# A change to a kernel

A Trainium2 kernel in raw Bass. Each change is traced through the code before it is run; then its result is given, and at the end why.

## The inputs

From the reference program:

~~~python
D_MODEL = 1024
BATCH = 1
SEQ = 512
DEPTH = 2
N_MIXERS = 2
N_GLA_LAYERS = (DEPTH + 1) // 2
N_SWA_LAYERS = DEPTH // 2
GLA_HEADS = 4
GLA_DK = D_MODEL // 2
GLA_DV = D_MODEL
GLA_HK = GLA_DK // GLA_HEADS
GLA_HV = GLA_DV // GLA_HEADS
GLA_GATE_RANK = 16
GLA_GATE_NORMALIZER = 16.0
GLA_CHUNK = 64
GLA_IN = 2 * GLA_DK + 2 * GLA_DV + GLA_GATE_RANK
SWA_HEAD_DIM = 64
SWA_Q_HEADS = D_MODEL // SWA_HEAD_DIM
SWA_GROUP = 8
SWA_KV_HEADS = SWA_Q_HEADS // SWA_GROUP
SWA_WINDOW = 128
SWA_BLOCK = SWA_WINDOW
SWA_IN = (SWA_Q_HEADS + 2 * SWA_KV_HEADS) * SWA_HEAD_DIM
D_FF = 4 * D_MODEL
NORM_EPS = 1e-6
POOL_WINDOWS = (2, 4, 8, 16)
POOL_GROUP = D_MODEL // 8
POOL_WIDTH = POOL_GROUP * len(POOL_WINDOWS)
SSM_D_INNER = D_MODEL
SSM_HEAD_DIM = 64
SSM_HEADS = SSM_D_INNER // SSM_HEAD_DIM
SSM_GROUPS = 2
SSM_STATE = 128
SSM_CONV = 4
SSM_CHUNK = 128
SSM_CONV_DIM = SSM_D_INNER + 2 * SSM_GROUPS * SSM_STATE
EVEN_IN = POOL_WIDTH + SSM_D_INNER + SSM_CONV_DIM + SSM_HEADS
def setup_inputs(seed=0):
    out = dict(first_inputs(seed))
    for name, value in second_inputs(seed + 1).items():
        if name != "x":
            out[name + "_2"] = value
    return out
def setup_inputs(seed=0):
    import zlib
    import numpy as np
    out = dict(_drawn_inputs(seed))
    spreads = {}
    factors = {'gla_b_gate_up': 8.0,
     'swa_sinks': 7.274,
     'pool_scale_2': 3.714,
     'conv_b_2': 8.0,
     'd_skip_2': 8.0,
     'ssm_norm_w_2': 4.522,
     'q_norm_w_2': 8.0,
     'kv_norm_w_2': 5.023,
     'fgate_b_2': 29.944}
    for name, (base, spread) in spreads.items():
        noise = np.random.default_rng([zlib.crc32(name.encode()), seed]).standard_normal(out[name].shape)
        drawn = base * np.exp(spread * noise) if base else spread * noise
        out[name] = __import__('jax').numpy.asarray(drawn.astype(out[name].dtype))
    for name, factor in factors.items():
        out[name] = (out[name] * factor).astype(out[name].dtype)
    return out
~~~

## The kernel

This version passes the check below. Parts that the changes do not touch are left out, as marked.

~~~python
import itertools
from contextlib import ExitStack
from dataclasses import dataclass
import numpy as np
import concourse.bass as bass
from concourse import mybir
F32 = mybir.dt.float32
F32R = mybir.dt.float32r
U32 = mybir.dt.uint32
BF16 = mybir.dt.bfloat16
ALU = mybir.AluOpType
ACT = mybir.ActivationFunctionType
AX = mybir.AxisListType.X
P = 128
T = 512
NT = 4
D = 1024
# ... lines 18 to 24 left out
C_ID, C_PW, C_TRIB, C_TRI, C_ONE, C_NEGM, C_SWA = 0, 128, 144, 272, 400, 528, 656
NCONST = 912
V_MIXPRE, V_MLPPRE, V_BQ, V_BK, V_PSC, V_CW, V_CB, V_SN, V_QN, V_KN = 0, 16, 32, 40, 42, 46, 94, 106, 114, 118
NV = 120
# ... lines 29 to 61 left out
        self.sem, self.n, self.at = sem, 0, {}
    def tick(self, *key, by=1):
        self.n += by
        if key:
            self.at[key] = self.n
        return by
# ... lines 68 to 72 left out
    def wait_ge(self, sig, *key):
        value = sig.n if not key else sig.at[key] if self.counted else sig.at.get(key, 0)
        if self.passed.get(sig, 0) < value:
            self.passed[sig] = value
            self.e.wait_ge(sig.sem, value)
# ... lines 78 to 83 left out
def program(nc, d, out):
    with ExitStack() as ctx:
# ... lines 86 to 89 left out
        def sb(name, shape, dt=F32):
            n = int(np.prod(shape[1:])) * 4
            t = at(name, base[0], shape, dt)
            base[0] += (n + 31) // 32 * 32
            return t
# ... lines 95 to 98 left out
        AH = sb("AH", [P, 8, T], F32R)
        al_off = base[0]
        AL = sb("AL", [P, 8, T], F32R)
        WH = sb("WH", [P, NS, RW], F32R)
        WL = sb("WL", [P, NS, RW], F32R)
        WS = sb("WS", [P, NS, RW])
        CK = sb("CK", [P, NCONST])
        VC = sb("VC", [P, NV])
        ROWS = sb("ROWS", [P, NR_])
        ST = sb("ST", [P, 256])
        JUNK = sb("JUNK", [P, D])
        SM = sb("SM", [P, 3, 4, 8])
        NSINK = sb("NSINK", [P, 16])
        MB = sb("MB", [P, 7 * P], BF16)
        PAIR = sb("PAIR", [96, 16], F32R)
        gb_off = base[0]
        GB = sb("GB", [P, 3, D])
        gb_end = base[0]
        X = sb("X", [P, NT, D])
        y_off = base[0]
        Y = sb("Y", [P, NT, D])
        tb_off = base[0]
        TB = sb("TB", [P, 2, D])
        assert base[0] <= end, base[0] - end
        PS = [ctx.enter_context(nc.psum_tensor(f"PS{i}", [P, 512], F32)) for i in range(8)]
# ... lines 124 to 134 left out
        TRI = CK[:, C_TRI:C_TRI + P]
        ONES = CK[:, C_ONE:C_ONE + P]
        NEGM = CK[:, C_NEGM:C_NEGM + P]
# ... lines 138 to 164 left out
        eXS = take("XS", [P, NT, D])
        eBC = take("BC", [P, 4, T])
        eBT = take("BT", [P, NT, 256])
        eCV = take("CV", [P, 4, T])
        eCB = take("CB", [P, 2, NT, P])
# ... lines 170 to 175 left out
        eAR = take("AR", [96, T], F32R)
        take = region("eg_", gb_off, gb_end)
        eACC0 = take("ACC0", [P, NT, T])
        eDF = take("DF", [P, 2, T])
        eACC1 = TB[:, :, :].rearrange("p a (b n) -> p (a b) n", b=2)
        eST = JUNK[:, :].rearrange("p (g n) -> p g n", g=2)
        eL = at("e_L", ah_off, [P, 3, NT, P])
        eM = at("e_M", ah_off + 3 * NT * P * 4, [P, 3, NT, P])
# ... lines 184 to 200 left out
        mm = Sig(ctx.enter_context(nc.semaphore("matmul_done")))
        sc = Sig(ctx.enter_context(nc.semaphore("scalar_done")))
        ve = Sig(ctx.enter_context(nc.semaphore("vector_done")))
        po = Sig(ctx.enter_context(nc.semaphore("pool_done")))
# ... lines 205 to 207 left out
        ld = {n: Sig(ctx.enter_context(nc.semaphore("ld_" + n))) for n in (
# ... lines 209 to 212 left out
        BA, BB = [0, 1, 2, 3], [4, 5, 6, 7]
        AHL = [(AH[:, k, :], AL[:, k, :]) for k in range(8)]
# ... lines 215 to 217 left out
        def cols(w, c0, n):
            return lambda kc: [(0, n, w[kc * P:(kc + 1) * P, c0:c0 + n])]
# ... lines 220 to 223 left out
        def stc(k, t):
            return ST[:, 96 + 4 * k + t:97 + 4 * k + t]
# ... lines 226 to 259 left out
        def weight_lo(e, w, i):
# ... lines 261 to 270 left out
        def weight_steps(put, e, w, name, nk, k0=0):
            for kc in range(k0, nk):
                put(e, w, first[name] + kc + NS)
                yield kc
        def gemm(e, w, name, kind, src, nk, xs, banks, ready, held, mw=P, head=None, tail=0, one_bank=False):
# ... lines 276 to 279 left out
            def one(kc, m, weight, x, cs=slice(0, T), start=False, stop=False):
                s, n, b = (i0 + kc) % NS, width(i0 + kc), banks[m]
                if kind == "F":
                    return e.matmul(PS[b][0:mw, cs], weight[:, s, m * mw:(m + 1) * mw], x[:, cs], start=start, stop=stop,
                                    skip_group_check=head is not None)
                c = m * n if one_bank else 0
                return e.matmul(PS[b][:, c:c + n], x[:, m * P:(m + 1) * P], weight[:, s, 0:n], start=start, stop=stop,
                                skip_group_check=head is not None or one_bank)
# ... lines 288 to 338 left out
                        q.then_inc(mm.sem, mm.tick("done", name, m))
# ... lines 340 to 354 left out
                        q.then_inc(mm.sem, mm.tick("done", name, m))
# ... lines 356 to 359 left out
        def narrow(e, w, name, src, b, xs, ready, held):
            if name not in first:
                first[name] = i = len(stream)
                rows = src[:, :].rearrange("(k p) c -> p k c", p=P)
# ... lines 364 to 376 left out
            q.then_inc(mm.sem, mm.tick("done", name, 0))
            mm.name("used", i)
        def run(steps):
            for _ in steps:
                pass
# ... lines 382 to 425 left out
        def feats(name):
            return lambda kc, half, rest=True: [(ve, "feat", name, half, kc) if rest else (sc, "feat", name, half, kc // 2)]
# ... lines 428 to 441 left out
        def pe_rms_close(e, w, name, wsrc, nk, xs, ready, held, evict="sum", head=None):
# ... lines 443 to 687 left out
                        e.activation(HH[:, j, :], HT[:, k, :], ACT.Square).then_inc(sc.sem, sc.tick("square", name, half, j))
# ... lines 689 to 835 left out
        def g_slot_free(h, k):
            j = g_slot(h, k)
            for h0 in range(h - 1, -1, -1):
                for k0 in range(3):
                    if g_slot(h0, k0) == j:
                        return [(po, "qdec", h0), (ve, "kinv", h0), (ve, "kend", h0)][k0]
            return (ve, "vecs")
# ... lines 843 to 866 stand in the diff
                held[gA[h]] = (ve, "q", h)
            narrow(e, w, "gla.r", gw, gB[0], AHL, feats("n0"), held)
            held[gB[0]] = (ve, "rank")
            def gate_in(t):
                b = gA[t]
# ... lines 872 to 878 left out
            for kc in gemm(e, w, "gla.k", "F", cols(gw, 512, 512), 8, AHL, gC, feats("n0"), held):
# ... lines 880 to 884 left out
            def decays(h):
# ... lines 886 to 888 left out
                w.wait_ge(ld["const"], 0)
# ... lines 890 to 934 left out
            def outputs(t):
                k = t % 2
                for h in range(4):
# ... lines 938 to 941 left out
                    q = e.matmul(PS[b][:, oc], gAT[:, k, h, :], Y[:, t, h * 256:(h + 1) * 256], start=True, stop=t == 0,
                                 skip_group_check=True)
                    if t:
                        w.wait_ge(ve, "state", t - 1, 3)
                        q = e.matmul(PS[b][:, oc], gQX[:, h, t, 0:P], gS[:, h, :], start=False, stop=True,
                                     skip_group_check=True)
# ... lines 948 to 975 left out
        def act_gla(e, w):
# ... lines 977 to 999 left out
            e.activation(MB[:, 2 * P:3 * P], IDENT, ACT.Copy).then_inc(sc.sem, sc.tick("masks"))
# ... lines 1001 to 1009 left out
            for kc in weight_steps(weight_hi, e, w, "gla.k", 8):
# ... lines 1011 to 1014 left out
                elif kc == 5:
                    for t in range(NT):
                        w.wait_ge(sc, "abs", t)
                        e.activation(gLN[:, t, :], gLN[:, t, :], ACT.Exp, scale=-1.0).then_inc(sc.sem, sc.tick("exp", t))
                elif kc == 6:
                    for t in range(NT):
                        w.wait_ge(sc, "exp", t)
                        e.activation(gLN[:, t, :], gLN[:, t, :], ACT.Ln, bias=1.0).then_inc(sc.sem, sc.tick("ln", t))
            for h in range(4):
                w.wait_ge(mm, "done", "gla.k", h)
                e.activation(gK[:, h, :], PS[gC[h]][:, :], ACT.Copy).then_inc(sc.sem, sc.tick("k", h))
            def decays(h):
# ... lines 1027 to 1029 left out
                e.activation(gE[j[0]], PS[b][:, :], ACT.Exp, scale=1.0 / 16).then_inc(sc.sem, sc.tick("dec", h))
                w.wait_ge(*g_slot_free(h, 1))
                e.activation(gE[j[1]], PS[b][:, :], ACT.Exp, scale=-1.0 / 16).then_inc(sc.sem, sc.tick("inv", h))
                w.wait_ge(ve, "last", h)
                e.activation(gBL[:, 1, h, :], gBL[:, 0, h, :], ACT.Exp, scale=1.0 / 16).then_inc(sc.sem, sc.tick("chunkdec", h))
                w.wait_ge(ve, "tocome", h)
                e.activation(gE[j[2]], gE[j[2]], ACT.Exp, scale=1.0 / 16).then_inc(sc.sem, sc.tick("end", h))
# ... lines 1037 to 1039 left out
            def values(cg, banks):
                for t in range(NT):
                    w.wait_ge(mm, "done", f"gla.v{cg}", t)
                    e.activation(Y[:, t, cg * 512:(cg + 1) * 512], PS[banks[t]][:, :], ACT.Copy).then_inc(
# ... lines 1044 to 1047 left out
            def squares(t):
                w.wait_ge(mm, "gout", t)
                for h in range(4):
                    w.wait_ge(sc)
                    e.activation(JUNK[:, 0:256], PS[gOUT[h]][:, (h % 2) * 256:(h % 2) * 256 + 256], ACT.Square,
                                 accum_out=ST[:, 80 + h:81 + h]).then_inc(sc.sem, sc.tick("gsq", t))
# ... lines 1054 to 1057 left out
            for kc in weight_steps(weight_hi, e, w, "gla.g0", 7):
                if kc in (2, 6):
                    squares(kc // 4)
# ... lines 1061 to 1063 left out
            for kc in weight_steps(weight_hi, e, w, "gla.g1", 6):
                if kc in (2, 5):
                    squares(2 + kc // 4)
            for t in range(NT):
                gate(t, 1)
            run(weight_steps(weight_hi, e, w, "gla.g1", 8, 6))
            act_feat(e, w, "gla.o", 0, gD, None, [(mm, "done", "gla.g1", 3)])
# ... lines 1071 to 1078 stand in the diff
            dve_norm_mid(e, w, "n0", 0)
            w.wait_ge(ve, "sq1")
            e.tensor_scalar(stc(2, 1), stc(0, 1), 1.0 / D, 1e-6, ALU.mult, ALU.add).then_inc(ve.sem, ve.tick("ms1"))
            w.wait_ge(sc, "sq", "n0", 1)
            w.wait_ge(ve, "ms1")
            e.scalar_tensor_tensor(stc(6, 1), stc(5, 1), 1.0 / D, stc(2, 1), ALU.mult, ALU.add).then_inc(
# ... lines 1085 to 1090 stand in the diff
                dve_norm_out(e, w, "n0", t)
            dve_feat(e, w, "n0", 0, BA, V_MIXPRE, [], range(2, 4))
            dve_feat(e, w, "n0", 1, BA, V_MIXPRE, [])
            e.tensor_tensor(PAIR[:, :], CK[0:96, C_ID:C_ID + 16], CK[0:96, C_ID + 32:C_ID + 48], ALU.add).then_inc(
                ve.sem, ve.tick("pair"))
            w.wait_ge(ld["rows"], 0)
# ... lines 1097 to 1119 left out
            for h in range(4):
# ... lines 1121 to 1141 left out
                e.tensor_tensor(ka, gKX[:, h, :, 64:128], dec[:, :, 1:2].broadcast_to((P, NT, 64)), ALU.mult).then_inc(
# ... lines 1143 to 1281 left out
        def pe_attention(e, w, A, held, steps):
            n, name = A.n, A.name
            for u in steps:
# ... lines 1285 to 1318 left out
                if 0 <= v < n:
# ... lines 1320 to 1329 left out
                    for i in range(0, H, per):
                        for kb in range(nk):
                            for par in range(2):
                                o = PS[b][64 * par:64 * par + 64, (c + i) * P:(c + i + per) * P]
                                q = e.matmul(o.rearrange("p (h n) -> p h n", h=per), G.v(2 * (c + i) + par, kb),
                                             p4[par][:, i:i + per, kb, :], start=kb == 0, stop=kb == nk - 1,
                                             skip_group_check=True)
# ... lines 1337 to 1339 left out
        def act_attention(e, w, A, steps):
            n, name = A.n, A.name
            for u in steps:
                G = A.ends(u - 4)
# ... lines 1344 to 1361 left out
                if u < n:
                    G, c, H = A.pairs[u]
                    W, gs, b = G.W, G.i % 3, A.sb + 2 * (u % 2)
                    for par in range(2):
# ... lines 1366 to 1369 left out
                        for i in range(H):
                            h = 2 * (c + i) + par
                            e.activation(S[:, i * W:(i + 1) * W], PS[b + par][:, i * W:(i + 1) * W], ACT.Exp,
                                         bias=SM[:, gs, 1, h:h + 1], scale=G.scale,
                                         accum_out=SM[:, gs, 2, h:h + 1]).then_inc(sc.sem, sc.tick("exp", name, u, par))
# ... lines 1375 to 1377 left out
        def dve_attention(e, w, A, steps):
            n, name = A.n, A.name
            for u in steps:
# ... lines 1381 to 1422 left out
                G = A.ends(u - 4)
# ... lines 1424 to 1477 left out
        def act_swa(e, w):
            act_feat(e, w, "mlp0", 1, BA, V_MIXPRE + 8, [])
            w.wait_ge(ve, "vecs")
            def q_out(g, ms=range(4)):
                for m in ms:
                    c = 4 * g + m
                    w.wait_ge(mm, "done", f"swa.q{g}", m)
                    for z in range(2):
                        r = slice(64 * z, 64 * z + 64)
                        e.activation(sQ[r, 2 * c + z, :], PS[(BB, BA)[g][m]][r, :], ACT.Identity,
                                     bias=VC[r, V_BQ + c:V_BQ + c + 1]).then_inc(sc.sem, sc.tick("swa.q", c))
# ... lines 1489 to 1551 left out
        def act_log1p(e, w, name, z, t1, u, ln):
# ... lines 1553 to 1555 left out
            e.activation(t1, t1, ACT.Exp, scale=-1.0).then_inc(sc.sem, sc.tick(name, "exp"))
# ... lines 1557 to 1572 left out
        ew = d["even_w_in_2"][0]
        eA, eB = BB, BA
        eX0 = eA[1:] + eA[:1]
        DTF = [eDT[:, j, :] for j in range(10)]
        DT = [a.rearrange("p (t e) -> p t e", t=NT) for a in DTF]
        U = TB[:, :, :].rearrange("p a (b n) -> p (a b) n", b=2)
        ACC = [eACC0, eACC1]
        EXS = [(ePH[:, k, :], ePL[:, k, :]) for k in range(4)] + AHL
        CONV_PART = ["ev.x0", "ev.x1", "ev.bc"]
        def conv_bank(c):
            return (eX0, eB, eB)[c // 4][c % 4]
        def heads(ap):
            return ap.rearrange("p (e v) -> p e v", v=64)
        def per_head(j, t, g):
            return DT[j][:, t, 8 * g:8 * g + 8].rearrange("p (e o) -> p e o", o=1).broadcast_to((P, 8, 64))
        def xe_buf(t, g):
# ... lines 1589 to 1594 stand in the diff
            run(gemm(e, w, "ev.u", "T", cols(ew, 0, 512), 8, AHL, eA, feats("mlp1"), held,
                     head=lambda: pe_feat(e, w, "mlp1", x_tile, lambda t: (ve, "x", "mlp1", t), 1, BA, held)))
            for t in range(NT):
                held[eA[t]] = (ve, "u", t)
            def pool_mean(g):
                b, gs = eA[g], slice(g * P, (g + 1) * P)
                w.wait_ge(*held[b])
                w.wait_ge(ld["bands"], 0)
# ... lines 1603 to 1609 left out
            def pool_mix(g):
                b = eA[g]
                w.wait_ge(ve, "mean", g)
                e.matmul(PS[b][:, :], ePW[:, g, :], eDF[:, g % 2, :], start=True, stop=True).then_inc(
                    mm.sem, mm.tick("mix", g))
# ... lines 1615 to 1667 left out
            def xs_tokens(c):
# ... lines 1669 to 1673 left out
                q.then_inc(mm.sem, mm.tick("xs", c))
# ... lines 1675 to 1687 left out
            def decay_rows():
                b = eA[3]
                w.wait_ge(*held[b])
                w.wait_ge(ve, "acs")
                for t in range(NT):
                    q = e.transpose(PS[b][0:16, t * P:(t + 1) * P], DT[2][:, t, :], IDENT)
                q.then_inc(mm.sem, mm.tick("rows"))
                held[b] = (ve, "rows")
            def products(g):
                b = eA[g]
                w.wait_ge(*held[b])
                w.wait_ge(sc, "silu", 11)
                for t in range(NT):
                    ts = slice(t * P, (t + 1) * P)
# ... lines 1702 to 1715 stand in the diff
                w.wait_ge(ve, "bt", 1)
                w.wait_ge(po, "xe", g, t)
                e.matmul(PS[b][:, :], eBT[:, t, g * P:(g + 1) * P], xe_buf(t, g), start=True, stop=True).then_inc(
                    mm.sem, mm.tick("state_in", g, t))
                held[b] = (ve, "st", g, t)
            def state_out(t, g):
# ... lines 1722 to 1764 stand in the diff
                                  held, BB, BA):
                if kc == 3:
                    ssm_feat(0)
                    ssm_feat(1)
            pe_feat(e, w, "ev.out", x_tile, lambda t: (ve, "x", "ev.out", t), 0, BA, held)
        def act_even(e, w):
            w.wait_ge(mm, "done", "mlp1.1", 3)
            load(e, "bands", (eBAND[:, :, :].rearrange("p a b -> p (a b)"), d["k_band"]),
                 (ePW[:, :, :], d["pool_w_2"][0].rearrange("g c d -> c g d")))
            act_feat(e, w, "mlp1", 1, BA, None, [])
            run(weight_steps(weight_hi, e, w, "ev.u", 8))
            def pool_mix(g):
                w.wait_ge(mm, "mix", g)
                e.activation(ePH[:, g, :], PS[eA[g]][:, :], ACT.Copy, scale=vcol(V_PSC + g)).then_inc(
                    sc.sem, sc.tick("mix", g))
# ... lines 1780 to 1783 left out
            def taps(c):
# ... lines 1785 to 1787 left out
                elif c < 8:
                    w.wait_ge(mm, "xs", c - 4)
                e.activation(eCV[:, c % 4, :], PS[conv_bank(c)][:, :], ACT.Identity, bias=vcol(V_CB + c),
                             scale=vcol(V_CW + 36 + c)).then_inc(sc.sem, sc.tick("tap", c))
            def silu(c):
                acc = eCV[:, c % 4, :]
                w.wait_ge(ve, "conv", c)
                e.activation(eBC[:, c - 8, :] if c >= 8 else acc, acc, ACT.Silu).then_inc(sc.sem, sc.tick("silu", c))
# ... lines 1796 to 1799 left out
            e.activation(eAR[:, :], CK[0:96, 0:T], ACT.Copy, scale=0.0).then_inc(sc.sem, sc.tick("rows0"))
            for kc in weight_steps(weight_hi, e, w, "ev.x0", 8):
# ... lines 1802 to 1809 left out
                elif kc == 3:
                    act_log1p(e, w, "softplus", DTF[0], DTF[1], DTF[2], DTF[4])
                    e.activation(ST[:, 140:156], ROWS[:, R_ALOG:R_ALOG + 16], ACT.Exp).then_inc(sc.sem, sc.tick("a"))
                elif kc == 7:
                    w.wait_ge(ve, "acs")
                    e.activation(DTF[3], DTF[2], ACT.Exp).then_inc(sc.sem, sc.tick("e3"))
                    w.wait_ge(ve, "tocome")
                    e.activation(DTF[4], DTF[4], ACT.Exp).then_inc(sc.sem, sc.tick("e4"))
                    w.wait_ge(ve, "total")
                    e.activation(DTF[5], DTF[5], ACT.Exp).then_inc(sc.sem, sc.tick("e5"))
            for g in range(2):
                for kc in weight_steps(weight_hi, e, w, ("ev.x1", "ev.z0")[g], 8):
# ... lines 1822 to 1824 left out
                        silu(4 * g + kc - 1)
            def z_cols(cg, banks):
                for t in range(NT):
                    w.wait_ge(mm, "done", f"ev.z{cg}", t)
                    w.wait_ge(ve, "x", "mlp1", t)
# ... lines 1830 to 1836 stand in the diff
                    e.activation(eAR[0:16, :], PS[eA[3]][0:16, :], ACT.Copy).then_inc(sc.sem, sc.tick("rows"))
                elif kc == 3:
                    for g in range(2):
# ... lines 1840 to 1864 stand in the diff
                        act_feat(e, w, "ssm", half, eB, V_SN, [(mm, "y", 15)])
                    w.wait_ge(ve, "yn", 3)
                    load(e, "ln_mix0", (GB[:, 0, :], row(d["ln_mix_g_2"][0], D)), (GB[:, 1, :], row(d["ln_mix_b_2"][0], D)))
        def dve_even(e, w):
            for t in range(NT):
                e.tensor_copy(MB[:, (3 + t) * P:(4 + t) * P], NEGM).then_inc(ve.sem, ve.tick("negm"))
            dve_feat(e, w, "mlp1", 1, BA, None, [])
            for t in range(NT):
                w.wait_ge(mm, "done", "ev.u", t)
                e.tensor_copy(U[:, t, :], PS[eA[t]][:, :]).then_inc(ve.sem, ve.tick("u", t))
            def pool_mean(g):
                w.wait_ge(mm, "mean", g)
                if g > 1:
                    w.wait_ge(mm, "mix", g - 2)
                e.tensor_copy(eDF[:, g % 2, :], PS[eA[g]][:, :]).then_inc(ve.sem, ve.tick("mean", g))
            def pool_mix(g):
                w.wait_ge(sc, "mix", g)
                e.scalar_tensor_tensor(ePL[:, g, :], PS[eA[g]][:, :], vcol(V_PSC + g), ePH[:, g, :].bitcast(F32), ALU.mult,
                                       ALU.subtract).then_inc(ve.sem, ve.tick("mix", g))
# ... lines 1884 to 1898 left out
            w.wait_ge(mm, "done", "ev.dt", 0)
            e.tensor_copy(eAT[:, :], PS[eA[0]][0:48, :]).then_inc(ve.sem, ve.tick("dtrow"))
# ... lines 1901 to 1913 left out
            for g in range(2):
                w.wait_ge(mm, "bt", g)
                e.tensor_copy(eBT[:, :, g * P:(g + 1) * P], PS[eB[1 + g]][:, :].rearrange("p (t n) -> p t n", t=NT)).then_inc(
                    ve.sem, ve.tick("bt", g))
            w.wait_ge(mm, "acs")
            e.tensor_copy(DTF[2], PS[eB[3]][:, 0:64]).then_inc(ve.sem, ve.tick("acs"))
            w.wait_ge(ve, "acs")
            e.tensor_tensor(DTF[4], PS[eB[3]][:, 64:128], DTF[2], ALU.subtract).then_inc(ve.sem, ve.tick("tocome"))
            e.tensor_copy(DTF[5], PS[eB[3]][:, 64:128]).then_inc(ve.sem, ve.tick("total"))
            e.tensor_scalar(DTF[6], DTF[2], -1.0, None, ALU.mult).then_inc(ve.sem, ve.tick("na"))
            def xs_tokens(c):
                g, cs, p4 = c // 4, slice(c * P, (c + 1) * P), PS[conv_bank(c)][:, :].rearrange("p (t e v) -> p t e v", t=NT, v=64)
                def pair(ap):
                    return ap.rearrange("p t (e v) -> p t e v", v=64)
                dt = DT[0][:, :, 2 * c:2 * c + 2].rearrange("p t (e o) -> p t e o", o=1).broadcast_to((P, NT, 2, 64))
                dsk = ROWS[:, R_DSK + 2 * c:R_DSK + 2 * c + 2].rearrange("p (o e i) -> p o e i", o=1, i=1).broadcast_to(
                    (P, NT, 2, 64))
                w.wait_ge(mm, "xs", c)
                e.tensor_tensor(pair(eXS[:, :, cs]), p4, dt, ALU.mult).then_inc(ve.sem, ve.tick("xs", c))
                e.tensor_tensor(pair(ACC[g][:, :, (c % 4) * P:(c % 4 + 1) * P]), p4, dsk, ALU.mult).then_inc(
                    ve.sem, ve.tick("skip", c))
            for g in range(2):
                for m in range(4):
                    taps(4 * g + m)
                for m in range(4):
                    xs_tokens(4 * g + m)
            w.wait_ge(sc, "rows")
            e.tensor_tensor(eAR[32:48, :], PS[eA[3]][0:16, :], eAR[0:16, :].bitcast(F32), ALU.subtract).then_inc(
                ve.sem, ve.tick("rows"))
# ... lines 1943 to 1952 stand in the diff
                w.wait_ge(mm, "done", "ev.z1", 3)
                if t > 1:
                    w.wait_ge(ve, "acc", g, t - 1)
                e.tensor_tensor(heads(eTM[:, g, :]), heads(PS[eA[1]][:, :]), per_head(3, t, g), ALU.mult).then_inc(
                    ve.sem, ve.tick("scaled", g, t))
                w.wait_ge(ve, "scaled", g, t)
                w.wait_ge(ve, "skip", 4 * g + 3)
                e.tensor_tensor(ACC[g][:, t, :], ACC[g][:, t, :], eTM[:, g, :], ALU.add).then_inc(
                    ve.sem, ve.tick("acc", g, t))
            def add(g, t):
                w.wait_ge(mm, "y", 8 * g + 7)
                w.wait_ge(*acc_in(g, t))
                e.tensor_tensor(ACC[g][:, t, :], PS[eB[t]][:, :], ACC[g][:, t, :], ALU.add).then_inc(
                    ve.sem, ve.tick("y", g, t))
            def gate(t):
                w.wait_ge(ve, "y", 1, t)
# ... lines 1969 to 1990 stand in the diff
            add(1, 0)
            gate(0)
            add(1, 1)
            gate(1)
            add(1, 2)
            add(1, 3)
            for t in range(NT):
                w.wait_ge(sc, "ysq", 1, t)
                e.tensor_scalar(stc(2, t), stc(0, t), 1.0 / D, 1e-6, ALU.mult, ALU.add).then_inc(ve.sem, ve.tick())
                w.wait_ge(ve)
                e.scalar_tensor_tensor(stc(3, t), stc(1, t), 1.0 / D, stc(2, t), ALU.mult, ALU.add).then_inc(
                    ve.sem, ve.tick("yms", t))
                w.wait_ge(po, "yrstd", t)
                e.tensor_scalar(Y[:, t, :], Y[:, t, :], stc(4, t), None, ALU.mult).then_inc(ve.sem, ve.tick("yn", t))
            for half in range(2):
                dve_feat(e, w, "ssm", half, eB, V_SN, [(mm, "y", 15)])
            dve_ln_close(e, w, "ev.out", BB, BA, ALPHA, GB[:, 0, :], GB[:, 1, :], (ld["ln_mix0"], 0),
                         [(mm, "done", "ev.out.1", 3)])
        def pool_even(e, w):
            for part in ("ev.u", "ev.bc"):
                run(weight_steps(weight_lo, e, w, part, 8))
            run(weight_steps(weight_lo, e, w, "ev.dt", 1))
            for part in ("ev.x0", "ev.x1", "ev.z0"):
                run(weight_steps(weight_lo, e, w, part, 8))
            def decayed(t, g):
                w.wait_ge(ve, "xs", 4 * g + 3)
                w.wait_ge(sc, "e4")
# ... lines 2018 to 2031 stand in the diff
                w.wait_ge(sc, "z", t, g)
# ... lines 2033 to 2043 stand in the diff
                w.wait_ge(ve, "yms", t)
                e.tensor_tensor(stc(4, t), stc(3, t), CK[:, C_PW:C_PW + 1], ALU.pow).then_inc(po.sem, po.tick("yrstd", t))
            pool_ln_close(e, w, "ev.out", 12)
        ow, wuq, wukv = d["odd_w_in_2"][0], d["w_uq_2"][0], d["w_ukv_2"][0]
        oB1, oB2 = BA, BB
# ... lines 2049 to 2051 left out
        KR = TB[0:96, 1, 0:512]
        KT = TB[0:96, 0, 512:1024]
        COS, SIN, PERM = oROPE[:, 0:T], oROPE[:, T:2 * T], oROPE[:, 2 * T:2 * T + P]
        S5 = [ST[:, 160 + 32 * j:192 + 32 * j] for j in range(3)]
        def causal_group(fox, t):
# ... lines 2057 to 2060 left out
            def gate(e, w, o, h):
                w.wait_ge(ve, "frow")
                e.matmul(o, PAIR[:, h:h + 1].broadcast_to((96, P)), oFR[:, 0:W], start=False, stop=False,
                         skip_group_check=True)
            def mla_score(e, w, o, h, first):
                w.wait_ge(ve, "mk", 3)
                w.wait_ge(ld["key_rope"], 0)
# ... lines 2068 to 2077 left out
        def pe_odd(e, w, held):
# ... lines 2079 to 2093 left out
            def rotate(x, n, b, *key):
                if held.get(b):
                    w.wait_ge(*held[b])
                w.wait_ge(ld["rope"], 0)
# ... lines 2098 to 2341 left out
            pe_feat(e, w, "mlp1", x_tile, lambda t: (ve, "x", "mlp1", t), 0, BA, held)
# ... lines 2343 to 2430 left out
def kernel(**inputs):
# ... lines 2432 to 2442 left out
    vecs = [inputs["ln_mix_pre"], inputs["ln_mlp_pre"], bi[:1024], k0, k0, k1, k1, inputs["pool_scale_2"],
            inputs["conv_w_2"], inputs["conv_b_2"], inputs["ssm_norm_w_2"], inputs["q_norm_w_2"],
            inputs["kv_norm_w_2"]]
    rows = [inputs["gla_b_gate_up"], inputs["gla_g_norm"], bi[1152:1280], inputs["swa_sinks"], inputs["dt_bias_2"],
# ... lines 2447 to 2456 left out
~~~

## The check

Each version is built for the chip and then run in the instruction-level simulator with its race detector on. The run must end, and the outputs must be finite and agree with the reference within bounds. A version can fail by a data race, a semaphore race, a deadlock, NaN or inf, wrong values, a read of memory that it has not written, or a refusal by the build. The simulator fills memory that was never written with NaN and refuses most reads of bytes that still belong to an earlier tile.

## Change 1, to the kernel above

~~~diff
--- before.py
+++ after.py
@@ -843,24 +843,24 @@
         def pe_gla(e, w, held):
             def first_half():
                 for t in range(2):
+                    w.wait_ge(ld["ident"], 0)
                     w.wait_ge(ve, "hn", "n0", t)
                     for j in range(4):
-                        if held.get(BA[j]):
-                            w.wait_ge(*held[BA[j]])
                         for c in range(2):
                             q = e.transpose(PS[BA[j]][:, (2 * c + t) * P:(2 * c + t + 1) * P], y_tile(t, 2 * j + c), IDENT)
                         if t:
                             q.then_inc(mm.sem, mm.tick("feat", "n0", 0, j))
                             held[BA[j]] = (ve, "feat", "n0", 0, 2 * j + 1)
+                    if t == 0:
+                        w.wait_ge(ld["vecs"], 0)
+                        e.transpose(PS[BB[0]][:, 0:NV], TB[0:NV, 0, 0:P], CK[0:NV, C_ID:C_ID + NV]).then_inc(
+                            mm.sem, mm.tick("vecs"))
+                        held[BB[0]] = (ve, "vecs")
             def second_half():
                 pe_feat(e, w, "n0", y_tile, lambda t: (ve, "hn", "n0", t), 1, BA, held)
             w.wait_ge(po, "rank0")
             for _ in range(14):
                 e.matmul(PS[7][:, :], gRK[:, 0:P], gRK[:, :], start=True, stop=True)
-            w.wait_ge(ld["vecs"], 0)
-            w.wait_ge(ld["ident"], 0)
-            e.transpose(PS[0][:, 0:NV], TB[0:NV, 0, 0:P], CK[0:NV, C_ID:C_ID + NV]).then_inc(mm.sem, mm.tick("vecs"))
-            held[0] = (ve, "vecs")
             first_half()
             run(gemm(e, w, "gla.q", "F", cols(gw, 0, 512), 8, AHL, gA, feats("n0"), held, head=second_half))
             for h in range(4):
@@ -1071,8 +1071,6 @@
             act_rms_close(e, w, "gla.out", 8, None, V_MLPPRE, True, [(mm, "done", "gla.out.1", 3)],
                           head=lambda: act_feat(e, w, "gla.o", 1, gD, None, []))
         def dve_gla(e, w):
-            w.wait_ge(mm, "vecs")
-            e.tensor_copy(VC[:, :], PS[0][:, 0:NV]).then_inc(ve.sem, ve.tick("vecs"))
             w.wait_ge(ld["x1"], 0)
             e.scalar_tensor_tensor(Y[:, 2, 0:512], X[:, 1, 0:512], 1.0, X[:, 1, 0:512], ALU.mult, ALU.mult,
                                    accum_out=stc(0, 1)).then_inc(ve.sem, ve.tick("sq1"))
@@ -1085,6 +1083,8 @@
                 ve.sem, ve.tick("ms", "n0", 1))
             for t in range(2):
                 dve_norm_out(e, w, "n0", t)
+            w.wait_ge(mm, "vecs")
+            e.tensor_copy(VC[:, :], PS[BB[0]][:, 0:NV]).then_inc(ve.sem, ve.tick("vecs"))
             dve_feat(e, w, "n0", 0, BA, V_MIXPRE, [], range(2))
             for t in range(2, 4):
                 dve_norm_mid(e, w, "n0", t)
@@ -1589,6 +1589,13 @@
             return eCV[:, t, :] if g == 0 else eXE[:, t, :]
         def even_ready(kc, half):
             return [(ve, "mix", kc)] if kc < 4 else [(ve, "feat", "ssm", half, kc - 4)]
+        def l_buf(u):
+            return eDF[:, u, :].rearrange("p (t n) -> p t n", t=NT) if u < 2 else eL[:, u % 3, :, :]
+        def m_buf(u):
+            return l_buf(u) if u < 2 else eM[:, u % 3, :, :]
+        def st_buf(g, t):
+            return eST[:, (g + t) % 2, :]
+        STATE = {2: (1, 0), 4: (2, 0), 6: (3, 0), 8: (0, 1), 10: (1, 1), 12: (2, 1), 14: (3, 1)}
         def acc_in(g, t):
             return (ve, "acc", g, t) if t else (ve, "skip", 4 * g + 3)
         def pe_even(e, w, held):
@@ -1702,14 +1709,6 @@
                     q = e.matmul(PS[b][:, ts], eBC[:, g, ts], eBC[:, 2 + g, ts], start=True, stop=True)
                 q.then_inc(mm.sem, mm.tick("cb", g))
                 held[b] = (sc, "cb", g)
-            for kc in gemm(e, w, "ev.z1", "T", cols(ew, 1024, 512), 8, AHL, eB, feats("mlp1"), held):
-                if kc == 1:
-                    decay_rows()
-                elif kc == 3:
-                    products(0)
-                    products(1)
-            for t in range(NT):
-                held[eB[t]] = (sc, "z", t, 1)
             def state_in(t, g):
                 b = eA[0]
                 w.wait_ge(*held[b])
@@ -1722,43 +1721,55 @@
                 b = eA[1]
                 w.wait_ge(*held[b])
                 w.wait_ge(ve, "st", g, t - 1)
-                e.matmul(PS[b][:, :], eBC[:, 2 + g, t * P:(t + 1) * P], eST[:, g, :], start=True, stop=True).then_inc(
+                e.matmul(PS[b][:, :], eBC[:, 2 + g, t * P:(t + 1) * P], st_buf(g, t - 1), start=True, stop=True).then_inc(
                     mm.sem, mm.tick("state_out", g, t))
                 held[b] = (ve, "scaled", g, t)
-            for u in range(18):
-                g = u // 8
-                if u < 16 and u % 8 == 0:
-                    state_in(0, g)
-                elif u < 16 and u % 8 in (1, 3):
-                    state_out(u % 8 // 2 + 1, g)
-                    state_in(u % 8 // 2 + 1, g)
-                elif u < 16 and u % 8 == 5:
-                    state_out(3, g)
+            def seg(u):
+                b = eA[2 + u % 2]
+                w.wait_ge(*held[b])
+                w.wait_ge(ve, "rows")
+                w.wait_ge(ve, "pair")
+                w.wait_ge(ve, "negm")
+                w.wait_ge(sc, "masks")
+                e.matmul(PS[b][:, :], PAIR[:, u:u + 1].broadcast_to((96, P)), eAR[:, :], start=True, stop=False,
+                         skip_group_check=True)
+                e.matmul(PS[b][:, :], MB[:, 2 * P:3 * P], MB[:, 3 * P:7 * P], start=False, stop=True,
+                         skip_group_check=True).then_inc(mm.sem, mm.tick("seg", u))
+                held[b] = (sc, "l", u)
+            for kc in gemm(e, w, "ev.z1", "T", cols(ew, 1024, 512), 8, AHL, eB, feats("mlp1"), held, tail=2):
+                if kc == 1:
+                    decay_rows()
+                elif kc == 3:
+                    products(0)
+                    products(1)
+                elif kc == 4:
+                    seg(0)
+                    seg(1)
+                elif kc == 5:
+                    state_in(0, 0)
+            for t in range(NT):
+                held[eB[t]] = (sc, "z", t, 1)
+            for u in range(2, 18):
                 if u < 16:
-                    b = eA[2 + u % 2]
-                    w.wait_ge(*held[b])
-                    w.wait_ge(ve, "rows")
-                    w.wait_ge(ve, "negm")
-                    w.wait_ge(sc, "masks")
-                    w.wait_ge(ve, "pair")
-                    e.matmul(PS[b][:, :], PAIR[:, u:u + 1].broadcast_to((96, P)), eAR[:, :], start=True, stop=False,
-                             skip_group_check=True)
-                    e.matmul(PS[b][:, :], MB[:, 2 * P:3 * P], MB[:, 3 * P:7 * P], start=False, stop=True,
-                             skip_group_check=True).then_inc(mm.sem, mm.tick("seg", u))
-                    held[b] = (sc, "l", u)
+                    seg(u)
+                if u in STATE:
+                    t, g = STATE[u]
+                    if t:
+                        state_out(t, g)
+                    if t < 3:
+                        state_in(t, g)
                 v = u - 2
-                if v >= 0:
-                    w.wait_ge(ve, "m", v)
-                    w.wait_ge(ve, "xs", 3 + 4 * (v // 8))
+                w.wait_ge(ve, "m", v)
+                w.wait_ge(ve, "xs", 3 + 4 * (v // 8))
+                for t in range(NT):
+                    if v % 8 == 0:
+                        w.wait_ge(*held[eB[t]])
+                    q = e.matmul(PS[eB[t]][:, (v % 8) * 64:(v % 8) * 64 + 64], m_buf(v)[:, t, :],
+                                 eXS[:, t, v * 64:v * 64 + 64], start=True, stop=True)
+                q.then_inc(mm.sem, mm.tick("y", v))
+                if v % 8 == 7:
                     for t in range(NT):
-                        if v % 8 == 0:
-                            w.wait_ge(*held[eB[t]])
-                        q = e.matmul(PS[eB[t]][:, (v % 8) * 64:(v % 8) * 64 + 64], eM[:, v % 3, t, :],
-                                     eXS[:, t, v * 64:v * 64 + 64], start=True, stop=True)
-                    q.then_inc(mm.sem, mm.tick("y", v))
-                    if v % 8 == 7:
-                        for t in range(NT):
-                            held[eB[t]] = (ve, "y", v // 8, t)
+                        held[eB[t]] = (ve, "y", v // 8, t)
             def ssm_feat(half):
                 pe_feat(e, w, "ssm", y_tile, lambda t: (ve, "yn", t), half, eB, held)
             for kc in pe_ln_close(e, w, "ev.out", lambda cg: cols(d["even_w_out_2"][0], cg * 512, 512), 12, EXS, even_ready,
@@ -1830,7 +1841,19 @@
                     e.activation(Y[:, t, cg * 512:(cg + 1) * 512], PS[banks[t]][:, :], ACT.Silu).then_inc(
                         sc.sem, sc.tick("z", t, cg))
             z_cols(0, eA)
-            for kc in weight_steps(weight_hi, e, w, "ev.z1", 8):
+            def decay(u):
+                w.wait_ge(mm, "seg", u)
+                w.wait_ge(ve, "na")
+                if u < 2:
+                    w.wait_ge(mm, "mix", 3)
+                else:
+                    w.wait_ge(mm, "done", "ev.z1", 3)
+                if u > 4:
+                    w.wait_ge(ve, "m", u - 3)
+                for t in range(NT):
+                    e.activation(l_buf(u)[:, t, :], PS[eA[2 + u % 2]][:, t * P:(t + 1) * P], ACT.Exp,
+                                 bias=DT[6][:, t, u:u + 1]).then_inc(sc.sem, sc.tick("l", u))
+            for kc in weight_steps(weight_hi, e, w, "ev.z1", 6):
                 if kc == 1:
                     w.wait_ge(mm, "rows")
                     w.wait_ge(sc, "rows0")
@@ -1840,25 +1863,23 @@
                         w.wait_ge(mm, "cb", g)
                         e.activation(eCB[:, g, :, :].rearrange("p t n -> p (t n)"), PS[eA[g]][:, :], ACT.Copy).then_inc(
                             sc.sem, sc.tick("cb", g))
+                elif kc == 4:
+                    decay(0)
+                    decay(1)
             z_cols(1, eB)
-            def squares(g):
-                for t in range(NT):
-                    w.wait_ge(ve if g and t < 2 else po, "yz", g, t)
-                    w.wait_ge(sc)
-                    e.activation(GB[:, 2, 0:512], Y[:, t, g * T:(g + 1) * T], ACT.Square, accum_out=stc(g, t)).then_inc(
-                        sc.sem, sc.tick("ysq", g, t))
-            for u in range(18):
-                if u < 16:
-                    w.wait_ge(mm, "seg", u)
-                    w.wait_ge(ve, "na")
-                    w.wait_ge(mm, "done", "ev.z1", 3)
-                    if u > 2:
-                        w.wait_ge(ve, "m", u - 3)
-                    for t in range(NT):
-                        e.activation(eL[:, u % 3, t, :], PS[eA[2 + u % 2]][:, t * P:(t + 1) * P], ACT.Exp,
-                                     bias=DT[6][:, t, u:u + 1]).then_inc(sc.sem, sc.tick("l", u))
-                if u in (9, 17):
-                    squares(u // 16)
+            run(weight_steps(weight_hi, e, w, "ev.z1", 8, 6))
+            def square(g, t):
+                w.wait_ge(ve if g and t < 2 else po, "yz", g, t)
+                w.wait_ge(sc)
+                e.activation(GB[:, 2, 0:512], Y[:, t, g * T:(g + 1) * T], ACT.Square, accum_out=stc(g, t)).then_inc(
+                    sc.sem, sc.tick("ysq", g, t))
+            for u in range(2, 16):
+                decay(u)
+                if u > 12:
+                    square(0, u - 13)
+            square(0, 3)
+            for t in range(NT):
+                square(1, t)
             for kc in act_ln_close(e, w, "ev.out", 12, BA, [(mm, "done", "ev.out.1", 3)]):
                 if kc == 3:
                     for half in range(2):
@@ -1943,10 +1964,12 @@
             def state_in(t, g):
                 w.wait_ge(mm, "state_in", g, t)
                 if t == 0:
-                    e.tensor_copy(eST[:, g, :], PS[eA[0]][:, :]).then_inc(ve.sem, ve.tick("st", g, t))
+                    if g:
+                        w.wait_ge(mm, "state_out", 0, 2)
+                    e.tensor_copy(st_buf(g, t), PS[eA[0]][:, :]).then_inc(ve.sem, ve.tick("st", g, t))
                 else:
                     w.wait_ge(po, "stdec", g, t)
-                    e.tensor_tensor(eST[:, g, :], PS[eA[0]][:, :], eST[:, g, :], ALU.add).then_inc(
+                    e.tensor_tensor(st_buf(g, t), PS[eA[0]][:, :], st_buf(g, t), ALU.add).then_inc(
                         ve.sem, ve.tick("st", g, t))
             def state_out(t, g):
                 w.wait_ge(mm, "state_out", g, t)
@@ -1969,22 +1992,23 @@
                 w.wait_ge(sc, "z", t, 1)
                 e.tensor_tensor(Y[:, t, T:2 * T], Y[:, t, T:2 * T], ACC[1][:, t, :], ALU.mult).then_inc(
                     ve.sem, ve.tick("yz", 1, t))
-            for u in range(18):
-                g = u // 8
-                if u < 16 and u % 8 == 0:
-                    state_in(0, g)
-                elif u < 16 and u % 8 in (1, 3):
-                    state_out(u % 8 // 2 + 1, g)
-                    state_in(u % 8 // 2 + 1, g)
-                elif u < 16 and u % 8 == 5:
-                    state_out(3, g)
-                if u < 16:
-                    w.wait_ge(sc, "l", u)
-                    w.wait_ge(sc, "cb", g)
-                    if u > 2:
-                        w.wait_ge(mm, "y", u - 3)
-                    e.tensor_tensor(eM[:, u % 3, :, :], eL[:, u % 3, :, :], eCB[:, g, :, :], ALU.mult).then_inc(
-                        ve.sem, ve.tick("m", u))
+            def decayed(u):
+                w.wait_ge(sc, "l", u)
+                w.wait_ge(sc, "cb", u // 8)
+                if u > 4:
+                    w.wait_ge(mm, "y", u - 3)
+                e.tensor_tensor(m_buf(u), l_buf(u), eCB[:, u // 8, :, :], ALU.mult).then_inc(ve.sem, ve.tick("m", u))
+            state_in(0, 0)
+            decayed(0)
+            decayed(1)
+            for u in range(2, 16):
+                if u in STATE:
+                    t, g = STATE[u]
+                    if t:
+                        state_out(t, g)
+                    if t < 3:
+                        state_in(t, g)
+                decayed(u)
                 if u == 9:
                     for t in range(NT):
                         add(0, t)
@@ -2018,14 +2042,18 @@
                 w.wait_ge(mm, "xs", 7)
                 e.tensor_tensor(heads(xe_buf(t, g)), heads(eXS[:, t, g * T:(g + 1) * T]), per_head(4, t, g), ALU.mult).then_inc(
                     po.sem, po.tick("xe", g, t))
-            for kc in weight_steps(weight_lo, e, w, "ev.z1", 8):
+            for kc in weight_steps(weight_lo, e, w, "ev.z1", 6):
                 if kc in (0, 2):
                     for t in range(3):
                         decayed(t, kc // 2)
             def decay_state(t, g):
-                w.wait_ge(mm, "state_out", g, t)
                 w.wait_ge(ve, "st", g, t - 1)
-                e.tensor_tensor(heads(eST[:, g, :]), heads(eST[:, g, :]), per_head(5, t, g), ALU.mult).then_inc(
+                w.wait_ge(sc, "e5")
+                if t == 2:
+                    w.wait_ge(mm, "state_out", g, 1)
+                elif g:
+                    w.wait_ge(mm, "state_out", 0, 3)
+                e.tensor_tensor(heads(st_buf(g, t)), heads(st_buf(g, t - 1)), per_head(5, t, g), ALU.mult).then_inc(
                     po.sem, po.tick("stdec", g, t))
             def gate(g, t):
                 w.wait_ge(ve, "y", g, t)
@@ -2033,11 +2061,13 @@
                 gs = slice(g * T, (g + 1) * T)
                 e.tensor_tensor(Y[:, t, gs], Y[:, t, gs], ACC[g][:, t, :], ALU.mult).then_inc(po.sem, po.tick("yz", g, t))
             decay_state(1, 0)
+            run(weight_steps(weight_lo, e, w, "ev.z1", 8, 6))
             decay_state(2, 0)
             decay_state(1, 1)
-            for t in range(NT):
+            decay_state(2, 1)
+            for t in range(NT):
+                w.wait_ge(ve, "m", 11 + t)
                 gate(0, t)
-            decay_state(2, 1)
             gate(1, 2)
             gate(1, 3)
             for t in range(NT):
~~~

### Trace

1. The diff in order.
- pe_gla: the `vecs` transpose moves from `PS[0]` ahead of `first_half` to `PS[BB[0]]` (bank 4) inside it at t == 0. The `ident` wait moves to its top, and the `held` test on BA goes.
- dve_gla: the VC copy moves behind `dve_norm_out` for t = 0, 1 and reads bank 4.
- Helpers: `l_buf`, `m_buf` (u < 2 in `eDF`), `st_buf` (slot (g+t)%2), `STATE`.
- pe_even: `seg` split out; seg 0, seg 1 and `state_in(0, 0)` go inside the `ev.z1` gemm, with tail=2; the loop starts at u = 2.
- act_even: `decay(0)`, `decay(1)` at kc 4; weight steps split 6 + 2; squares spread out.
- dve_even: states by `STATE`, `decayed(u)`.
- pool_even: weight steps split 6 + 2, out-of-place `decay_state`, and gates that wait for `m`.

2. Vecs on PE. Does bank 4 have another owner? The warm-up writes `PS[7]`, and no printed line uses bank 4 before the transpose. A later gemm meets `held[BB[0]] = (ve, "vecs")`. BA banks 0 to 3 have no earlier printed writer, since the former one was the vecs transpose, so dropping the `held` test there loses nothing. `ld["ident"]` precedes the first transpose. PE waits for `hn` 0, then `ld["vecs"]`; DVE reaches its `mm "vecs"` wait after `hn` 1. No cycle.

3. Who reads VC early? The n0 feature copies scale by VC. Formerly the tick came before `hn`, so waiting for PE's transposes covered it. Now `hn` 1 comes before the copy, so ScalarE needs its own wait on `(ve, "vecs")`. The bodies of `act_feat` and `dve_feat`, and lines 977 to 999 and 1001 to 1009, are left out. `act_swa` shows an explicit `w.wait_ge(ve, "vecs")` ahead of a VC read. If `act_feat` has one, DVE's read is covered as well wherever it waits for ScalarE's half. This stays open as a risk, not a finding. TB is also read later now; `g_slot_free` ends with `(ve, "vecs")`, which follows the PE read, so slots guarded by it remain guarded.

4. `eDF` as L and M for u = 0, 1. ACC0 takes 4·512·4 = 8192 bytes and eDF 4096, together the 12288 of GB. The last users of eDF are the pool-mix matmuls; `decay` waits for `(mm, "mix", 3)`, and TensorE matmuls complete in program order, so mix 2 is done too. `decayed(0)` multiplies in place, element on element at one address, in fp32. Does something overwrite it before y 0 or y 1 reads it? `GB[:, 2, 0:512]`, the junk of `square`, starts at byte 8192 and is exactly `eDF[:, 0, :]`. `square(0, 0)` waits for `(po, "yz", 0, 0)`, pool gate waits for `(ve, "y", 0, 0)`, and `add` waits for `(mm, "y", 7)`. y 0 is therefore done. Closed.

5. `eL`/`eM` rings on AH. The z1 gemm reads AH; u = 0, 1 stay off it, and `decay(2)` waits for `(mm, "done", "ev.z1", 3)`. M at u = 2 follows through `(sc, "l", 2)`. Slots: u = 2 takes slot 2, 3 slot 0, 4 slot 1, all first uses. u = 5 reuses slot 2: ScalarE waits for m 2, DVE for y 2. u = 15 uses slot 0 after m 12 and y 12. The new bound `u > 4` is right.

6. Banks of seg. eA = [4, 5, 6, 7]. seg 0 uses bank 6, whose printed earlier reader is the z0 copy before `z1` steps; seg 1 uses bank 7, held by `(ve, "rows")`, which itself waits for ScalarE's rows copy. seg 2 waits for `l` 0. `state_in(0, 0)` uses bank 4, held by `(sc, "cb", 0)` from products at kc 3. `state_out(1, 0)` uses bank 5, held by `(sc, "cb", 1)`. Different engines are kept apart on each bank.

7. State ring, by hand.
- st(0,0) slot 0. stdec(0,1) writes slot 1 from slot 0 after st(0,0); st(0,1) adds into slot 1.
- stdec(0,2) writes slot 0 after `mm state_out 0 1`, the reader of slot 0.
- st(1,0) writes slot 1 after `mm state_out 0 2`, its matmul reader. The pool's own read of slot 1 in stdec(0,2) finished before st(0,2).
- stdec(1,1) writes slot 0 after `mm state_out 0 3`, its last reader.
- stdec(1,2) writes slot 1 after `mm state_out 1 1`.
- state_out(3,1) reads `st_buf(1, 2)` = slot 1, untouched afterwards in the printed code.
The pool's factor DT[5] now has an explicit `sc "e5"` wait. The Trainium skill's warning that Pool cores are not ordered between consecutive instructions does not bite: each instruction stays on its own partitions, and a semaphore through `ve "st"` stands between.

8. Deadlock inside z1. PE at kc 4 waits for `rows`, `pair`, `negm`, `masks` and `z`, which ScalarE issues by kc 1 or earlier and DVE after `xs_tokens` or earlier. ScalarE at kc 4 waits for seg 0 and 1. PE at kc 5 waits for `xe 0 0`, issued by the pool at kc 0, and for cb 0 from kc 3. DVE's `state_in(0, 0)` then runs, and the pool's `decay_state(1, 0)` follows. ScalarE issues `z_cols(1, eB)` before weight steps 6 and 7; those steps fill slot index kc + NS, for a later gemm, so z1's tail does not need them if NS ≥ 2. The `gla.g1` code has the same 6 + 2 form. How gemm yields under tail=2 is left out; kc 5 is the last step ahead of a two-step tail.

9. The loop. PE u = 2: seg 2 (l 0), state_out(1,0) (st 0 0), state_in(1,0), y 0 (m 0 and z). DVE u = 2 takes those two and m 2. u = 4: stdec(0,2) follows st(0,1), and the pool's weight steps wait for ScalarE's after `z_cols`, none of which wait for DVE's u = 4. u = 8: PE state_in(0,1) waits for st 0 2 from DVE u = 4. u = 9: PE issues y 7; DVE makes m 9, then `add(0, t)`; PE at u = 10 waits for those adds only at y 8, after state_out(1,1). u = 12: stdec(1,2) precedes the pool gates. u = 14: state_out(3,1) needs st 1 2. u = 16, 17: y 14 and y 15. No circle.

10. Squares against gates. ScalarE after `decay(13)` waits for yz 0 0, whose gate waits for m 11; after `decay(15)` for yz 0 2, that is m 13, with l 13 already issued; `square(0, 3)` needs m 14. All lie behind issued decays. DVE's `ysq 1 t` wait comes after every `ysq 0 t` on the same counter, so both sums are present.

11. Weighing. No fault follows from the printed lines. The riskiest new access in the SSM part is the `eDF` overlay, closed by `w.wait_ge(mm, "mix", 3)` before and `w.wait_ge(mm, "y", 7)` ahead of the squares. The remaining doubt is step 3: if the feature copies lack a wait on `vecs`, a data race on VC would be met first. Forecast: the version passes.

Verdict before the run: it passes the check (chance of passing: 77 in 100).

### Result

The version passed the check.

## Why change 1 passed

A near version produced NaN or inf:

~~~text
NonfiniteError: dt.float32@PS6_set:[[512, 128], [1, 128]]_acted has 2344 nonfinite elements, 14.306640625%
~~~

From that version to this one (the hunks that bear on the fault; 2 others are left out):

~~~diff
--- before.py
+++ after.py
@@ -110,5 +110,5 @@
         SM = sb("SM", [P, 3, 4, 8])
         NSINK = sb("NSINK", [P, 16])
-        MB = sb("MB", [P, 3 * P], BF16)
+        MB = sb("MB", [P, 7 * P], BF16)
         PAIR = sb("PAIR", [96, 16], F32R)
         gb_off = base[0]
@@ -1730,6 +1730,10 @@
                 w.wait_ge(ve, "rows")
                 w.wait_ge(ve, "pair")
-                e.matmul(PS[b][:, :], PAIR[:, u:u + 1].broadcast_to((96, P)), eAR[:, :], start=True, stop=True).then_inc(
-                    mm.sem, mm.tick("seg", u))
+                w.wait_ge(ve, "negm")
+                w.wait_ge(sc, "masks")
+                e.matmul(PS[b][:, :], PAIR[:, u:u + 1].broadcast_to((96, P)), eAR[:, :], start=True, stop=False,
+                         skip_group_check=True)
+                e.matmul(PS[b][:, :], MB[:, 2 * P:3 * P], MB[:, 3 * P:7 * P], start=False, stop=True,
+                         skip_group_check=True).then_inc(mm.sem, mm.tick("seg", u))
                 held[b] = (sc, "l", u)
             for kc in gemm(e, w, "ev.z1", "T", cols(ew, 1024, 512), 8, AHL, eB, feats("mlp1"), held, tail=2):
@@ -1879,4 +1888,6 @@
                     load(e, "ln_mix0", (GB[:, 0, :], row(d["ln_mix_g_2"][0], D)), (GB[:, 1, :], row(d["ln_mix_b_2"][0], D)))
         def dve_even(e, w):
+            for t in range(NT):
+                e.tensor_copy(MB[:, (3 + t) * P:(4 + t) * P], NEGM).then_inc(ve.sem, ve.tick("negm"))
             dve_feat(e, w, "mlp1", 1, BA, None, [])
             for t in range(NT):
@@ -1951,9 +1962,4 @@
             e.tensor_tensor(eAR[32:48, :], PS[eA[3]][0:16, :], eAR[0:16, :].bitcast(F32), ALU.subtract).then_inc(
                 ve.sem, ve.tick("rows"))
-            for g in range(2):
-                w.wait_ge(mm, "cb", g)
-                e.tensor_tensor(eCB[:, g, :, :], PS[eA[g]][:, :].rearrange("p (t n) -> p t n", t=NT),
-                                TRI.rearrange("p (o n) -> p o n", o=1).broadcast_to((P, NT, P)), ALU.mult).then_inc(
-                                    ve.sem, ve.tick("cb", g))
             def state_in(t, g):
                 w.wait_ge(mm, "state_in", g, t)
@@ -1989,9 +1995,8 @@
             def decayed(u):
                 w.wait_ge(sc, "l", u)
-                w.wait_ge(ve, "cb", u // 8)
+                w.wait_ge(sc, "cb", u // 8)
                 if u > 4:
                     w.wait_ge(mm, "y", u - 3)
-                e.scalar_tensor_tensor(m_buf(u), l_buf(u), 1.0, eCB[:, u // 8, :, :], ALU.min, ALU.mult).then_inc(
-                    ve.sem, ve.tick("m", u))
+                e.tensor_tensor(m_buf(u), l_buf(u), eCB[:, u // 8, :, :], ALU.mult).then_inc(ve.sem, ve.tick("m", u))
             state_in(0, 0)
             decayed(0)
~~~

The place most likely to break is the mask inside `seg`, which the change moved and issues for u = 0 and 1 within the `ev.z1` gemm. `decay` takes `ACT.Exp` of `PS[eA[2 + u % 2]]` plus the bias from `DT[6]`. That is likely a difference of cumulative decays, positive on the non-causal side of the diagonal. The line that keeps it finite is `e.matmul(PS[b][:, :], MB[:, 2 * P:3 * P], MB[:, 3 * P:7 * P], start=False, stop=True,`. It adds the four copies of `NEGM` to the sums begun with `start=True`; the waits on `negm` and `masks` precede it, and `seg` is ticked only after it.

The near version lacks that matmul. It masked `eCB` with `TRI` and clipped with `1.0 ... ALU.min` in `decayed`, after the Exp. The message names PS6 `_acted`: bank 6 is `eA[2]`, so likely `decay` at an even u. Its shape is one 128 by 128 token tile, and 2344 of 16384 is 14.3066%, fewer than the 8128 elements on one side of the diagonal. The later min would make +inf finite, but the simulator rejects the Exp's own result. That rule comes from the message; the values inside `NEGM` are not printed.

On a chip. No chip run of this version is shown, and a pass in the simulator leaves that open.

The trace in hindsight. The forecast was right. Steps 4, 5 and 7 decided it: the `eDF` overlay, the rings from u = 5, and the two state slots, each closed by a printed wait; they recount correctly. Step 8 lists `negm` and `masks` as waits, but no step asks whether the unmasked Exp could overflow, the fault of the near version. Step 3 rested on the left-out `act_feat` and `dve_feat`; step 8 left gemm's tail unseen. The pass settles for the simulator that `VC` is not read early and that the tail does not hang. Step 6 relied on the printed part of bank 6's history.

To carry over. When a change moves a masked exponential, check that the mask is added to the exponent and ordered before the Exp; a min or triangular product afterwards does not stop the checker from rejecting an inf in the Exp's output.
